# A change to a kernel

A Trainium2 kernel in raw Bass. Each change is traced through the code before it is run; then its result is given, and at the end why.

## The inputs

From the reference program:

~~~python
D_MODEL = 1024
BATCH = 1
SEQ = 256
DEPTH = 2
GRID_W = 64
CTX_LEN = 256
N_MOD = 9
D_FF = 2816
EPS = 1e-6
ROPE_BASE = 10000.0
RET_WIDTH = D_MODEL // 2
RET_HEADS = 4
RET_HEAD_DIM = RET_WIDTH // RET_HEADS
RET_CHUNK = 128
S5_WIDTH = D_MODEL - RET_WIDTH
S5_GROUP = 16
S5_GROUPS = S5_WIDTH // S5_GROUP
S5_STATE = 64
S5_DT_MIN = 0.001
S5_DT_MAX = 0.1
AB_IN_WIDTH = 4 * RET_WIDTH + S5_WIDTH
NA_HEADS = 16
NA_HEAD_DIM = D_MODEL // NA_HEADS
NA_KH_MAX = 8
NA_KW = 16
NA_QBLOCK_W = 16
NA_KSPAN_W = 2 * NA_KW
NEG_INF = -1e30
kernel_name = "hybrid_retention_s5_natten_macaron_dit"
~~~

The reference program's inputs, by name, type and shape:

~~~text
x: float32 [1, 256, 1024]
c: float32 [1, 1024]
ctx: float32 [1, 256, 1024]
c_ctx: float32 [1024]
w_mod: float32 [2, 1024, 9216]
b_mod: float32 [2, 9216]
norm_g: float32 [2, 3, 1024]
ffn_w1: float32 [2, 2, 1024, 5632]
ffn_w2: float32 [2, 2, 2816, 1024]
w_in_ab: float32 [1, 1024, 2560]
w_out_ab: float32 [1, 1024, 1024]
ret_decay_logit: float32 [1, 2, 4]
s5_lam_re: float32 [1, 2, 32, 64]
s5_lam_im: float32 [1, 2, 32, 64]
s5_log_dt: float32 [1, 2, 32]
s5_b_re: float32 [1, 2, 32, 64, 16]
s5_b_im: float32 [1, 2, 32, 64, 16]
s5_c_re: float32 [1, 2, 32, 16, 64]
s5_c_im: float32 [1, 2, 32, 16, 64]
s5_d: float32 [1, 512]
s5_glu_w: float32 [1, 512, 512]
s5_glu_b: float32 [1, 512]
na_w_qkv: float32 [1, 1024, 3072]
na_w_o: float32 [1, 1024, 1024]
na_rpb: float32 [1, 16, 15, 31]
final_g: float32 [1024]
~~~

## The kernel

This version passes the check below. Parts that the changes do not touch are left out, as marked.

~~~python
from contextlib import ExitStack
import numpy as np
import concourse.bass as bass
from concourse import mybir
F32 = mybir.dt.float32
F32R = mybir.dt.float32r
ALU = mybir.AluOpType
ACT = mybir.ActivationFunctionType
AX = mybir.AxisListType
P = 128
D = 1024
KT = D // P
NCTX = 256
NLAT = 256
T = NCTX + NLAT
HALVES = ((0, 0, NCTX), (1, NCTX, T))
FF = 2816
BLOCKS = (12, 10)
N_MOD = 9
# ... lines 20 to 24 left out
CHUNKS = N_MOD * KT
UNITS_MOD = CHUNKS
FIRST_UNITS = KT
# ... lines 28 to 35 left out
BASE, SIZE, ORDER = {}, {}, []
_n = 0
for _name, _count in SEGMENTS:
    BASE[_name], SIZE[_name] = _n, _count
# ... lines 40 to 42 left out
MOD_BESIDE = {"ffn0.up0": (8, 2, 1, 5), "ffn0.down0": (18, 1, 0, 4), "ffn0.up1": (22, 2, 0, 5),
# ... lines 44 to 47 left out
for _name in ORDER:
    if _name in MOD_BESIDE:
        MOD_LOADS[_name] = tuple(_at)
        for _slot in range(MOD_BESIDE[_name][1]):
# ... lines 52 to 58 stand in the diff
KSCALE = float(P) ** -0.5
STATE = ("lre", "lim", "ldt", "k", "r", "t", "dt", "a", "u", "sin", "shalf", "em1", "rad", "cm1", "cos", "nre",
         "wre", "wim", "x0", "x1", "x2", "l0r", "l0i", "l1r", "l1i", "l2r", "l2i", "l3r", "l3i", "l4r", "l4i")
C_IDENT, C_SWAP, C_COS, C_SIN, C_STEP, C_WINDOW = 0, 128, 256, 512, 768, 896
C_END = 960
# ... lines 64 to 90 left out
def weight_tiles(x):
# ... lines 92 to 94 left out
    for f in range(4):
# ... lines 96 to 98 left out
        down = x["ffn_w2"][f // 2, f % 2]
        put(f"ffn{f}.down0", column_tiles(down[:BLOCKS[0] * P], P))
        put(f"ffn{f}.down1", column_tiles(down[BLOCKS[0] * P:], P))
    w_in = column_tiles(x["w_in_ab"][0], 256)
# ... lines 103 to 107 left out
    for n, segment in enumerate(("na_q", "na_k", "na_v")):
# ... lines 109 to 111 left out
def laid_out(x):
    out = {"tiles": weight_tiles(x)}
    out["h"] = np.concatenate([x["ctx"][0], x["x"][0]]).T.reshape(KT, P, T).transpose(1, 0, 2)
    cond = np.stack([x["c_ctx"], x["c"][0]])
# ... lines 116 to 125 stand in the diff
    out["s5_rows"] = np.stack([by_state(a) for a in (x["s5_lam_re"][0], x["s5_lam_im"][0], dt)], 1).reshape(P, 96)
    skip = np.zeros((32, 16, 32), np.float32)
    skip[np.arange(32), :, np.arange(32)] = x["s5_d"][0].reshape(16, 32).T
    out["s5_skip"] = skip.reshape(32, 512)
    b = np.stack([x["s5_b_re"][0], x["s5_b_im"][0]]).reshape(2, 2, 16, 2, 64, 16)
    out["s5_b"] = b.transpose(3, 4, 0, 2, 1, 5).reshape(P, 1024)
# ... lines 132 to 139 left out
def program(nc, i, out):
    with ExitStack() as ctx:
        def sem(name):
            return ctx.enter_context(nc.semaphore(name))
        def sbuf(name, shape, dt=F32, scope=ctx):
            return scope.enter_context(nc.sbuf_tensor(name, shape, dt))
        const = sbuf("const", [P, C_END])
        ones = sbuf("ones", [P, P])
        eps = sbuf("eps", [P, 1])
        mean_c = sbuf("mean_c", [P, 1])
        warm = sbuf("warm", [P, 1])
        std = sbuf("std", [P, 4])
        total = sbuf("total", [P, 4])
        rstd = sbuf("rstd", [P, 4])
        h = sbuf("h", [P, KT, T])
        a_hi = sbuf("a_hi", [P, KT, T], F32R)
        a_lo = sbuf("a_lo", [P, KT, T], F32R)
        w_raw = sbuf("w_raw", [P, 2, 2048])
        w_hi = sbuf("w_hi", [P, 2, 2048], F32R)
        w_lo = sbuf("w_lo", [P, 2, 2048], F32R)
        columns = sbuf("columns", [P, COLUMNS])
        bias_mod, gains, glu_b = columns[:, C_BIAS:C_GAIN], columns[:, C_GAIN:C_GLU], columns[:, C_GLU:C_COND]
        cond = sbuf("cond", [P, 2, D])
        half_pi = sbuf("half_pi", [P, 1])
        magic = sbuf("magic", [P, 1])
        cond_k = sbuf("cond_k", [P, KT, 2])
        modv = sbuf("modv", [P, 2 * CHUNKS, 2])
        mod_acc = sbuf("mod_acc", [P, 2, 2, 2])
        gain = sbuf("gain", [P, 2, KT])
        sq = sbuf("sq", [P, 2, T])
        sq_acc = sbuf("sq_acc", [P, T])
        stat = sbuf("stat", [P, 2 * 2 * 2 * (P + 1)])
        scaled = sbuf("scaled", [P, 2, T])
        normed = sbuf("normed", [P, 2, T])
        gate = sbuf("gate", [P, 2, KT])
# ... lines 175 to 181 stand in the diff
            g_lo = sbuf("g_lo", [P, BLOCKS[0], T], F32R, ffn)
            sil = sbuf("sil", [P, 2, T], F32, ffn)
            gated = sbuf("gated", [P, 2, T], F32, ffn)
            with ExitStack() as mod:
# ... lines 186 to 195 stand in the diff
            us = sbuf("us", [P, 16, P], F32, even)
            qk = sbuf("qk", [P, 8, T], F32, even)
            vtok = sbuf("vtok", [P, 4, 512], F32, even)
# ... lines 199 to 230 left out
        with ExitStack() as na:
            q_t = sbuf("q_t", [P, KT, NLAT], F32, na)
            k_t = sbuf("k_t", [P, KT, T], F32, na)
            v_tok = sbuf("v_tok", [P, 4, D], F32, na)
            prob_t = sbuf("prob_t", [P, 4, T], F32, na)
            diag = sbuf("diag", [P, 4, P], F32, na)
            negmax = sbuf("negmax", [P, UNITS], F32, na)
# ... lines 238 to 244 stand in the diff
        hi_ready, lo_ready = sem("hi_ready"), sem("lo_ready")
# ... lines 246 to 254 stand in the diff
        total_ready, std_ready = sem("total_ready"), sem("std_ready")
        rstd_ready, rstd_spread = sem("rstd_ready"), sem("rstd_spread")
        scaled_ready, a_hi_ready = sem("scaled_ready"), sem("a_hi_ready")
        a_ready, gain_ready = sem("a_ready"), sem("gain_ready")
        g_hi_ready, normed_lat = sem("g_hi_ready"), sem("normed_lat")
        dve_chain = sem("dve_chain")
        final_ready = sem("final_ready")
        s5_sem = {n: sem("s5_" + n) for n in (
# ... lines 263 to 272 left out
        NORM_OF = (0, 2, 3, 5)
        FFN_T0 = (0, 0, 0, NCTX)
        NORM_T0 = (0, 0, 0, 0, 0, NCTX, NCTX)
        AFTER_NORM = ("ffn0.up0", "s5_in", "ffn1.up0", "ffn2.up0", "na_k", "ffn3.up0")
# ... lines 277 to 293 left out
            return 0 if norm == 0 else (KT - 1 if "down" in last_h_tile(norm) else KT - 2)
        def last_h_tile(norm):
            return {1: "ffn0.down1", 2: "ab_out", 3: "ffn1.down1", 4: "ffn2.down1", 5: "na_out", 6: "ffn3.down1"}[norm]
# ... lines 297 to 310 left out
        def early(value, n):
            return isinstance(value, int) and value < n
        def mod_at(segment, it, slot):
            first, per, begin, count = MOD_BESIDE.get(segment, (0, 0, 0, 0))
# ... lines 315 to 325 left out
        def c_products(engine, b, to, x):
            qd = slice(4 * b, 4 * b + 4)
            for n, (p, z) in enumerate(x):
                c = c_in[:, p, qd, :].rearrange("p c (a k) -> p c a k", a=1).broadcast_to([P, 4, 4, 16])
                l = pows[:, z, qd, :].rearrange("p c (n a) -> p c n a", a=1).broadcast_to([P, 4, 4, 16])
                ins = engine.tensor_tensor(to[n].rearrange("p (c n k) -> p c n k", c=4, n=4), c, l, ALU.mult)
            return ins
        def c_combine(engine, b, ri, of, op):
            for g in range(2):
                at = slice(64 * g, 64 * g + 64)
                ins = engine.tensor_tensor(cp[at, b % 2, :, ri, 1:9, 16 * g:16 * g + 16],
# ... lines 337 to 358 left out
                             ).then_inc(na_sem["bias"], 16)
        @block.sync
        def _(sp):
            def fetch_mod(segment, it, slot):
# ... lines 363 to 365 left out
                per, begin = MOD_BESIDE[segment][1:3]
                sp.wait_ge(mod_ready, u if per == 1 or early(it, begin + 1) else u - 1)
                src = i["w_mod"][bass.ds(u, 1)].rearrange("a p c -> (a p) c")
                sp.dma_start(mod_raw[:, slot].rearrange("p a c -> p (a c)"), src).then_inc(mod_in[slot], 16)
            def fetch_weights(n, size, slot):
                if not early(n, 2):
                    sp.wait_ge(lo_ready, n - 1)
                src = i["tiles"][bass.ds(n, 1), :, 0:size].rearrange("a p c -> (a p) c")
                sp.dma_start(w_raw[:, slot, 0:size], src).then_inc(w_in[slot], 16)
# ... lines 375 to 402 stand in the diff
                body(segment, 0, its == 1)
                if segment == "ffn0.down1":
                    sp.wait_ge(mod_ready, 32)
                    sp.dma_start(b_raw[:].rearrange("p n c k -> p (n c k)"), i["s5_b"]).then_inc(s5_sem["loads"], 16)
                    sp.dma_start(c_in[:].rearrange("p n c k -> p (n c k)"), i["s5_c"]).then_inc(s5_sem["loads"], 16)
                if its > 2:
                    with sp.Fori(1, its - 1) as it:
# ... lines 410 to 412 left out
            for k in range(KT):
                sp.wait_ge(final_ready, k + 1)
                sp.dma_start(out[k], out_t[:, k, :]).then_inc(out_stored, 16)
            sp.wait_ge(out_stored, 16 * KT)
        @block.scalar
        def _(act):
            def split_hi(n, size, slot):
                act.wait_ge(w_in[slot], 8 * (n + 2 - slot))
                if not early(n, 2):
                    act.wait_ge(pe_done, n - 1)
                nc.scalar.activation(w_hi[:, slot, 0:size], w_raw[:, slot, 0:size], ACT.Copy).then_inc(hi_ready, 1)
            def up(segment):
                t0 = FFN_T0[int(segment[3])]
                opens = segment in AFTER_NORM
                def finish(it, slot):
                    act.wait_ge(pe_done, BASE[segment] + 2 * it + slot + 1)
                    nc.scalar.activation(sil[:, slot, t0:T], ps[slot][:, 0, t0:T], ACT.Silu).then_inc(sil_ready, 1)
                    act.wait_ge(ps_free[slot], BASE[segment] // 2 + it + 1)
                    g = g_hi[:, bass.ds(2 * it + slot, 1), t0:T].rearrange("p a t -> p (a t)")
                    nc.scalar.activation(g, gated[:, slot, t0:T], ACT.Copy).then_inc(g_hi_ready, 1)
                def body(it, last):
                    for slot in range(2):
                        nxt = width(segment) if not (last and slot) else width(segment_of(BASE[segment] + SIZE[segment]))
                        split_hi(BASE[segment] + 2 * it + slot + 1, nxt, 1 - slot)
                        finish(it, slot)
                if opens:
# ... lines 439 to 463 stand in the diff
                nxt = segment_of(BASE[segment] + SIZE[segment])
                k_norm = NORM_BESIDE.get(segment)
                tiles = SIZE[segment]
                def step(t, slot, first=False):
                    if segment == "ab_out" and t == 0:
                        pass
# ... lines 470 to 494 left out
            def norm(k_norm):
                t0 = NORM_T0[k_norm]
                c0 = t0 // P
                nc.scalar.activation(warm[:], eps[:], ACT.Sqrt)
                for k in range(norm_first(k_norm), KT):
                    square(k_norm, k, k % 2)
                act.wait_ge(total_ready, k_norm + 1)
# ... lines 502 to 518 stand in the diff
                        ins = nc.scalar.activation(a_hi[:, k, b:e], scaled[:, k % 2, b:e], ACT.Identity,
                                                   bias=modv[:, col(k_norm, 0) + k, half:half + 1],
                                                   scale=gain[:, half, k:k + 1])
                    ins.then_inc(a_hi_ready, 1)
# ... lines 523 to 530 stand in the diff
                    act.wait_ge(S["act"], 1)
                    nc.scalar.activation(q_("t"), q_("r"), ACT.Tanh, scale=0.5).then_inc(S["tanh"], 1)
                if t == 1:
                    act.wait_ge(S["act"], 2)
                    nc.scalar.activation(q_("t"), q_("a"), ACT.Tanh, scale=0.5).then_inc(S["tanh"], 1)
                    nc.scalar.activation(q_("sin"), q_("u"), ACT.Sin, scale=TWO_PI).then_inc(S["sin"], 1)
                    nc.scalar.activation(q_("shalf"), q_("u"), ACT.Sin, scale=TWO_PI / 2).then_inc(S["sin"], 1)
# ... lines 538 to 543 left out
            def mixer0():
                S, R = s5_sem, ret_sem
# ... lines 546 to 588 left out
                def scan_rates(pair):
                    if pair >= 2:
                        act.wait_ge(S["scan"], pair - 1)
                    for d in range(2):
                        ins = nc.scalar.activation(rates[:, pair % 2, d, :, 1:P],
                                                   ones[:, 1:P].rearrange("p (a j) -> p a j", a=1).broadcast_to([P, 2, P - 1]), ACT.Copy,
                                                   scale=r4[:, 2 * pair + d:2 * pair + d + 1])
                    ins.then_inc(S["rates"], 1)
                def sines(b):
# ... lines 598 to 601 left out
                    nc.scalar.activation(tcos[:, b % 2], tcos[:, b % 2], ACT.Sin, bias=half_pi[:, 0:1],
                                         scale=-TWO_PI).then_inc(S["tables"], 1)
# ... lines 604 to 699 left out
            def mixer1():
# ... lines 701 to 737 left out
                def high(tile):
                    act.wait_ge(N["o"], 4 * tile + 4)
                    nc.scalar.activation(
                        a_hi[:, tile, NCTX:T].rearrange("p (r c) -> p r c", c=GRID_W),
                        bank[tile % 2][:, 0:NLAT].rearrange("p (r c) -> p r c", c=GRID_W)[:, :, ::-1],
                        ACT.Copy).then_inc(N["hi"], 1)
                exps(0)
                exps(1)
                for j in range(PAIRS):
                    copy_turned(j)
                    if j + 2 < PAIRS:
                        exps(j + 2)
                    if j >= 2 and j % 2 == 0:
# ... lines 751 to 767 stand in the diff
            norm(6)
        @block.vector
        def _(dve):
            chain = [0]
            def link(ins):
                chain[0] += 1
                ins.then_inc(dve_chain, 1)
                dve.wait_ge(dve_chain, chain[0])
            def split_lo(n, size, slot):
                dve.wait_ge(hi_ready, n + 1)
# ... lines 778 to 784 stand in the diff
                        between()
                    if n >= 2:
                        dve.wait_ge(mod_summed, done + n - 1)
                    nc.vector.scalar_tensor_tensor(junk[:, v], raw[:, c], 1.0, cond[:, v], ALU.mult, ALU.mult,
                                                   accum_out=mod_acc[:, acc, c, v:v + 1]).then_inc(mod_summed, 1)
                dve.wait_ge(mod_summed, done + 4)
                at = bass.ds(2 * u, 2)
                nc.vector.tensor_tensor(modv[:, at, :], mod_acc[:, acc],
                                        bias_mod[:, at].rearrange("p (m a) -> p m a", a=1).broadcast_to([P, 2, 2]),
                                        ALU.add).then_inc(mod_ready, 1)
            def mod_beside(segment, it, slot, between):
# ... lines 796 to 799 left out
                begin = MOD_BESIDE[segment][2]
                dve.wait_ge(mod_in[slot], 16 * (MOD_LOADS[segment][slot] + it + 1 - begin))
                mod_unit(u, mod_raw[:, slot], mod_junk, slot, between)
            def up(segment):
                t0 = FFN_T0[int(segment[3])]
                opens = segment in AFTER_NORM
# ... lines 806 to 809 left out
                def low(j, slot):
                    dve.wait_ge(g_hi_ready, g_base(segment) + j + 1)
                    hi, lo = [x[:, bass.ds(j, 1), t0:T].rearrange("p a t -> p (a t)") for x in (g_hi, g_lo)]
# ... lines 813 to 822 left out
                if opens:
                    split_lo(BASE[segment] + 2, width(segment), 0)
                    gating(0, 0)
                    low(0, 0)
# ... lines 827 to 834 stand in the diff
                low(SIZE[segment] - 1, 1)
            def residual(n, slot, at, pair, t0, gated_by=gate):
                dve.wait_ge(pe_done, n + 1)
                for m in range(pair):
                    for half, b, e in halves(t0):
                        ins = nc.vector.scalar_tensor_tensor(
# ... lines 841 to 844 left out
            def down(segment):
# ... lines 846 to 872 left out
            def norm(k_norm):
                t0 = NORM_T0[k_norm]
                g = (k_norm // 3) * 24 + (k_norm % 3) * KT
                dve.wait_ge(mod_ready, (col(k_norm, 1) + KT) // 2)
                for v in range(2):
# ... lines 878 to 886 stand in the diff
                dve.wait_ge(rstd_spread, k_norm + 1)
                scale(0)
                scale(1)
                for k in range(KT):
                    dve.wait_ge(scaled_ready, KT * k_norm + min(k + 2, KT))
                    if t0 == 0:
                        link(nc.vector.tensor_scalar(normed[:, k % 2, 0:NCTX], scaled[:, k % 2, 0:NCTX], gain[:, 0, k:k + 1],
                                                     modv[:, col(k_norm, 0) + k, 0:1], ALU.mult, ALU.add))
                    dve.wait_ge(normed_lat, KT * k_norm + k + 1)
                    nc.vector.tensor_tensor(a_lo[:, k, t0:T], normed[:, k % 2, t0:T], a_hi[:, k, t0:T].bitcast(F32),
                                            ALU.subtract).then_inc(a_ready, 1)
                    if k < KT - 2:
# ... lines 899 to 908 stand in the diff
            def prepare(tile):
                S = s5_sem
                mul, add, sub = ALU.mult, ALU.add, ALU.subtract
                def tt(o, a, b, op):
                    link(nc.vector.tensor_tensor(q_(o), q_(a), q_(b), op))
# ... lines 914 to 1021 left out
            def mixer0():
                S, R = s5_sem, ret_sem
# ... lines 1024 to 1037 left out
                def build_w(b):
# ... lines 1039 to 1046 left out
                    for n, (x, z) in enumerate(((0, 0), (1, 1), (0, 1), (1, 0))):
                        ins = nc.vector.tensor_tensor(o[n], bs[x], ls[z], mul)
# ... lines 1049 to 1052 left out
                    for ri, op in ((0, sub), (1, add)):
                        for g in range(2):
                            at = slice(64 * g, 64 * g + 64)
                            ins = nc.vector.tensor_tensor(wb[at, :, ri, :, 16 * g:16 * g + 16],
# ... lines 1057 to 1126 left out
                def mask(hd):
# ... lines 1128 to 1134 left out
                    for t in range(2):
                        at = d[:, 0, 384 * t:384 * t + P]
                        ins = nc.vector.tensor_tensor(at, at, const[:, C_IDENT:C_IDENT + P], add)
# ... lines 1138 to 1165 left out
                for m in range(4):
                    ins = nc.vector.tensor_tensor(a_lo[:, 4 + m, :], y[:, m, :], a_hi[:, 4 + m, :].bitcast(F32), sub)
# ... lines 1168 to 1210 left out
            def mixer1():
# ... lines 1212 to 1262 left out
                low(PAIRS // 2 - 1)
                pair_down("na_out", 4, NCTX)
# ... lines 1265 to 1288 stand in the diff
            root_mean(6)
            dve.wait_ge(rstd_spread, 7)
            for k in range(KT):
                nc.vector.scalar_tensor_tensor(out_t[:, k, :], h[:, k, NCTX:T], gains[:, 48 + k:49 + k],
                                               ps_sum[:, NCTX:T], ALU.mult, ALU.mult).then_inc(final_ready, 1)
        @block.gpsimd
        def _(pool):
            def add_squares(k_norm):
                t0 = NORM_T0[k_norm]
                pool.wait_ge(sq_summed, KT * k_norm)
                for k in range(1, KT - 2):
# ... lines 1300 to 1302 left out
                    nc.gpsimd.tensor_tensor(sq_acc[:, t0:T], sq[:, 0, t0:T] if k == 1 else sq_acc[:, t0:T],
                                            sq[:, k % 2, t0:T], ALU.add).then_inc(sq_summed, 2 if k == 1 else 1)
            def mixer0():
# ... lines 1306 to 1310 left out
                pool.wait_ge(pe_done, BASE["s5_in"])
                nc.gpsimd.memset(rates[:, :, :, :, 0:1], 0.0)
# ... lines 1313 to 1318 stand in the diff
                if f == 1:
                    mixer0()
                if f == 3:
                    mixer1()
                if f:
                    add_squares(NORM_OF[f])
            add_squares(6)
        @block.tensor
        def _(pe):
            def turn(dst, src, n=P):
                return pe.transpose(dst, src, const[0:n, C_IDENT:C_IDENT + n])
            def three(dst, w, x, start, stop_, before_lo=None):
                pe.matmul(dst, w[1], x[0], start=start, stop=False)
                pe.matmul(dst, w[0], x[0], start=False, stop=False)
                if before_lo:
                    before_lo()
                return pe.matmul(dst, w[0], x[1], start=False, stop=stop_)
            def up(segment):
                t0 = FFN_T0[int(segment[3])]
                def body(it):
                    for slot in range(2):
                        pe.wait_ge(lo_ready, BASE[segment] + 2 * it + slot + 1)
                        pe.wait_ge(ps_free[slot], BASE[segment] // 2 + it)
                        w = [x[:, slot].rearrange("p (k h f) -> p k h f", k=KT, h=2) for x in (w_hi, w_lo)]
                        for k in range(KT):
                            for m in range(2):
                                mm = three(ps[slot][:, m, t0:T], [x[:, k, m] for x in w],
# ... lines 1346 to 1352 stand in the diff
            def down(segment):
                f, b = int(segment[3]), int(segment[-1])
                t0, K = FFN_T0[f], BLOCKS[b]
                g_end = g_base(segment) + K
                with pe.Fori(0, SIZE[segment] // 2) as it:
                    for slot in range(2):
                        pe.wait_ge(lo_ready, BASE[segment] + 2 * it + slot + 1)
                        pe.wait_ge(ps_free[slot], BASE[segment] // 2 + it)
                        pe.wait_ge(g_split, g_end - 2)
                        w = [x[:, slot, 0:K * P].rearrange("p (k f) -> p k f", k=K) for x in (w_hi, w_lo)]
                        for k in range(K):
                            if k == K - 2:
                                pe.wait_ge(g_split, g_end)
                            mm = three(ps[slot][:, 0, t0:T], [x[:, k] for x in w],
                                       (g_hi[:, k, t0:T], g_lo[:, k, t0:T]), k == 0, k == K - 1)
# ... lines 1368 to 1389 stand in the diff
                    mm = pe.matmul(ps_sum[:, t * P:(t + 1) * P], rstd[:, t:t + 1].broadcast_to([P, P]),
                                   const[:, C_IDENT:C_IDENT + P], start=True, stop=True)
                mm.then_inc(rstd_spread, 1)
            def opening(k_norm):
                segment, t0 = AFTER_NORM[k_norm], FFN_T0[int(AFTER_NORM[k_norm][3])] if "ffn" in AFTER_NORM[k_norm] else 0
# ... lines 1395 to 1397 left out
                for slot, k in order:
# ... lines 1399 to 1405 left out
                    for m in range(2):
                        lo = (lambda: pe.wait_ge(a_ready, KT * k_norm + k + 1)) if slot == 0 and m == 0 else None
# ... lines 1408 to 1411 left out
            def mixer0():
                S, R = s5_sem, ret_sem
# ... lines 1414 to 1642 left out
            def mixer1():
# ... lines 1644 to 1691 left out
                        scores_of(j + 2)
                    if j:
                        outputs_of(j - 1)
# ... lines 1695 to 1717 stand in the diff
                if f == 3:
                    mixer1()
                if f:
                    norm(NORM_OF[f])
                    spread(NORM_OF[f])
# ... lines 1723 to 1742 left out
~~~

## The check

Each version is built for the chip and then run in the instruction-level simulator with its race detector on. The run must end, and the outputs must be finite and agree with the reference within bounds. A version can fail by a data race, a semaphore race, a deadlock, NaN or inf, wrong values, a read of memory that it has not written, or a refusal by the build. The simulator fills memory that was never written with NaN and refuses most reads of bytes that still belong to an earlier tile.

## Change 1, to the kernel above

~~~diff
--- before.py
+++ after.py
@@ -52,7 +52,8 @@
             _at[_slot] += MOD_BESIDE[_name][3]
 BIAS_BESIDE = ("na_q", "na_v")
 C_BIAS, C_GAIN, C_GLU, C_COND = 0, 2 * CHUNKS, 2 * CHUNKS + 56, 2 * CHUNKS + 60
-COLUMNS = 2 * CHUNKS + 76
+C_PICK = C_COND + 2 * KT
+COLUMNS = C_PICK + 2
 MAGIC = 1.5 * 2 ** 23
 LN2_HI, LN2_LO = 0.693359375, -2.12194440e-4
 TWO_PI = float(np.nextafter(np.float32(2 * np.pi), np.float32(0)))
@@ -116,10 +117,12 @@
     out["cond"] = np.repeat(cond.reshape(1, 2 * D), P, 0)
     out["columns"] = np.concatenate(
         [by_partition(x["b_mod"]), by_partition(x["norm_g"]), by_partition(x["final_g"]), by_partition(x["s5_glu_b"]),
-         cond.reshape(2, KT, P).transpose(2, 1, 0).reshape(P, 2 * KT)], 1)
+         cond.reshape(2, KT, P).transpose(2, 1, 0).reshape(P, 2 * KT),
+         (np.arange(P)[:, None] % 32 == np.arange(2)).astype(np.float32)], 1)
     out["w_mod"] = (x["w_mod"].transpose(0, 2, 1).reshape(UNITS_MOD, 2, P, D).transpose(0, 2, 1, 3)
                     .reshape(UNITS_MOD, P, 2 * D))
-    out["w_scale"] = x["w_mod"][0][:, D:2 * D].reshape(KT, P, D).transpose(1, 0, 2)
+    out["w_start"] = (x["w_mod"][0][:, 0:2 * D].reshape(KT, P, 2, KT, P).transpose(3, 1, 0, 2, 4)
+                      .reshape(KT, P, KT, 2 * P))
     def by_state(a):
         return a.reshape(2, 16, 2, 64).transpose(2, 3, 1, 0).reshape(P, 32)
     dt = np.repeat(x["s5_log_dt"][0][:, :, None], 64, 2)
@@ -175,7 +178,7 @@
         ps_all = ctx.enter_context(nc.psum_tensor("ps_all", [P, 4, 512], F32))
         ps = [ps_all[:, 2 * n:2 * n + 2] for n in range(2)]
         bank = [ctx.enter_context(nc.psum_tensor(f"bank{n}", [P, 512], F32)) for n in range(4)]
-        ps_mod, ps_sum = bank[2], bank[3]
+        ps_sum = bank[3]
         glu_to = [[ps[0][:, 0, :], ps[0][:, 1, :]], [bank[2][:], bank[0][:]]]
         with ExitStack() as ffn:
             g_hi = sbuf("g_hi", [P, BLOCKS[0], T], F32R, ffn)
@@ -186,10 +189,9 @@
                 mod_raw = sbuf("mod_raw", [P, 2, 2, D], F32, mod)
                 mod_junk = sbuf("mod_junk", [P, 2, D], mybir.dt.bfloat16, mod)
         with ExitStack() as start:
-            start_raw = sbuf("start_raw", [P, FIRST_UNITS // 2, 2, D], F32, start)
-            start_scale = sbuf("start_scale", [P, KT, D], F32, start)
-            start_junk = sbuf("start_junk", [P, 2, D], mybir.dt.bfloat16, start)
-            start_row = sbuf("start_row", [2, D], F32, start)
+            start_w = sbuf("start_w", [P, KT, KT, 2 * P], F32, start)
+            start_row = sbuf("start_row", [P, 2, 2 * P], F32, start)
+            cond_pad = sbuf("cond_pad", [P, KT, 32], F32, start)
         with ExitStack() as end:
             out_t = sbuf("out_t", [P, KT, NLAT], F32, end)
         with ExitStack() as even:
@@ -238,7 +240,7 @@
             rowsum = sbuf("rowsum", [P, UNITS], F32, na)
             recip = sbuf("recip", [P, UNITS], F32, na)
             bias = sbuf("bias", [P, NH, 6, GRID_W], F32, na)
-        const_in, columns_in, h_in, cond_in = sem("const_in"), sem("columns_in"), sem("h_in"), sem("cond_in")
+        const_in, ident_in, columns_in, cond_in = sem("const_in"), sem("ident_in"), sem("columns_in"), sem("cond_in")
         set_done = sem("set_done")
         cond_ready = sem("cond_ready")
         w_in = [sem("w_in0"), sem("w_in1")]
@@ -246,9 +248,11 @@
         pe_done = sem("pe_done")
         ps_free = [sem("ps_free0"), sem("ps_free1")]
         mod_in = [sem("mod_in0"), sem("mod_in1")]
-        start_in = [sem(f"start_in{n}") for n in range(FIRST_UNITS // 2)]
-        scale_in = [sem(f"scale_in{n}") for n in range(4)]
+        h_in = [sem(f"h_in{n}") for n in range(KT // 2)]
+        start_in = [sem(f"start_in{n}") for n in range(KT)]
+        start_even, start_hi, start_lo = sem("start_even"), sem("start_hi"), sem("start_lo")
         start_product, start_copied, start_turned = sem("start_product"), sem("start_copied"), sem("start_turned")
+        start_gain = sem("start_gain")
         mod_summed, mod_ready = sem("mod_summed"), sem("mod_ready")
         sil_ready, g_split = sem("sil_ready"), sem("g_split")
         sq_ready, sq_summed = sem("sq_ready"), sem("sq_summed")
@@ -375,28 +379,30 @@
             def body(segment, it, last):
                 for slot in range(2):
                     n = BASE[segment] + 2 * it + slot
-                    if not (last and slot):
+                    if early(n, 1):
+                        pass
+                    elif not (last and slot):
                         fetch_weights(n + 1, width(segment), 1 - slot)
                     elif segment_of(BASE[segment] + SIZE[segment]):
                         fetch_weights(n + 1, width(segment_of(BASE[segment] + SIZE[segment])), 0)
                     fetch_mod(segment, it, slot)
-            def fetch_start(n):
-                sp.dma_start(start_raw[:, n].rearrange("p a c -> p (a c)"), i["w_mod"][n]).then_inc(start_in[n], 16)
-            def fetch_scale(n):
-                sp.dma_start(start_scale[:, 2 * n:2 * n + 2], i["w_scale"][:, 2 * n:2 * n + 2]).then_inc(scale_in[n], 16)
+            def fetch_start(m):
+                sp.dma_start(start_w[:, m].rearrange("p k c -> p (k c)"), i["w_start"][m].rearrange("p k c -> p (k c)")
+                             ).then_inc(start_in[m], 16)
             sp.dma_start(columns[:], i["columns"]).then_inc(columns_in, 16)
+            fetch_start(0)
+            for n in range(KT // 2):
+                sp.dma_start(h[:, 2 * n:2 * n + 2, :].rearrange("p k t -> p (k t)"),
+                             i["h"][:, 2 * n:2 * n + 2, :].rearrange("p k t -> p (k t)")).then_inc(h_in[n], 16)
+            sp.dma_start(const[:, C_IDENT:C_IDENT + P], i["const"][:, C_IDENT:C_IDENT + P]).then_inc(ident_in, 16)
+            fetch_weights(0, 2048, 0)
+            fetch_start(1)
+            fetch_start(2)
+            fetch_weights(1, 2048, 1)
+            for m in range(3, KT):
+                fetch_start(m)
+            sp.dma_start(const[:, P:C_END], i["const"][:, P:C_END]).then_inc(const_in, 16)
             sp.dma_start(cond[:].rearrange("p v c -> p (v c)"), i["cond"]).then_inc(cond_in, 16)
-            fetch_start(0)
-            fetch_scale(0)
-            sp.dma_start(const[:], i["const"]).then_inc(const_in, 16)
-            fetch_start(1)
-            sp.dma_start(h[:].rearrange("p k t -> p (k t)"), i["h"].rearrange("p k t -> p (k t)")).then_inc(h_in, 16)
-            fetch_scale(1)
-            fetch_start(2)
-            fetch_scale(2)
-            fetch_start(3)
-            fetch_scale(3)
-            fetch_weights(0, 2048, 0)
             for segment in ORDER:
                 mixer_loads(sp, segment)
                 its = SIZE[segment] // 2
@@ -439,25 +445,21 @@
                     split_hi(BASE[segment] + 2, width(segment), 0)
                     finish(0, 0)
                     finish(0, 1)
-                    if segment == "ffn1.up0":
-                        act.wait_ge(cond_in, 32)
+                    if segment in ("ffn0.up0", "ffn1.up0"):
+                        act.wait_ge(cond_in, 16 if segment == "ffn0.up0" else 32)
                         nc.scalar.activation(cond[:], cond[:], ACT.Silu).then_inc(cond_ready, 1)
                 with act.Fori(1 if opens else 0, SIZE[segment] // 2 - 1) as it:
                     body(it, False)
                 body(SIZE[segment] // 2 - 1, True)
             def square(k_norm, k, slot):
                 t0 = NORM_T0[k_norm]
-                if k_norm:
-                    per = 1 if "down" in last_h_tile(k_norm) else 2
-                    if per == 1:
-                        n = (BASE[last_h_tile(k_norm)] + k - slot) // 2
-                    else:
-                        n = (BASE[last_h_tile(k_norm)] + k // 2) // 2
-                    act.wait_ge(ps_free[slot if per == 1 else (k // 2) % 2], n + 1)
+                per = 1 if "down" in last_h_tile(k_norm) else 2
+                if per == 1:
+                    n = (BASE[last_h_tile(k_norm)] + k - slot) // 2
                 else:
-                    act.wait_ge(h_in, 16)
-                if not early(KT * k_norm + k, 2):
-                    act.wait_ge(sq_summed, KT * k_norm + k - 1)
+                    n = (BASE[last_h_tile(k_norm)] + k // 2) // 2
+                act.wait_ge(ps_free[slot if per == 1 else (k // 2) % 2], n + 1)
+                act.wait_ge(sq_summed, KT * k_norm + k - 1)
                 nc.scalar.activation(sq[:, slot, t0:T], h[:, bass.ds(k, 1), t0:T].rearrange("p a t -> p (a t)"),
                                      ACT.Square).then_inc(sq_ready, 1)
             def down(segment):
@@ -502,17 +504,8 @@
                 nc.scalar.activation(std[:, c0:], total[:, c0:], ACT.Sqrt, bias=eps[:, 0:1]).then_inc(std_ready, 1)
                 if k_norm == 6:
                     return
-                n = BASE[AFTER_NORM[k_norm]] + 1
-                if k_norm == 0:
-                    act.wait_ge(start_product, 1)
-                    for m in range(2):
-                        ins = nc.scalar.activation(start_row[:, 512 * m:512 * m + 512], bank[m][0:2, :], ACT.Copy)
-                    ins.then_inc(start_copied, 1)
-                    act.wait_ge(w_in[0], 16)
-                    nc.scalar.activation(w_hi[:, 0, :], w_raw[:, 0, :], ACT.Copy).then_inc(hi_ready, 1)
-                else:
-                    split_hi(n, 2048, 1)
-                act.wait_ge(gain_ready, k_norm + 1)
+                split_hi(BASE[AFTER_NORM[k_norm]] + 1, 2048, 1)
+                act.wait_ge(gain_ready, k_norm)
                 for k in range(KT):
                     act.wait_ge(scaled_ready, KT * k_norm + k + 1)
                     for half, b, e in halves(t0):
@@ -523,8 +516,42 @@
                     nc.scalar.activation(normed[:, k % 2, NCTX:T], scaled[:, k % 2, NCTX:T], ACT.Identity,
                                          bias=modv[:, col(k_norm, 0) + k, 1:2],
                                          scale=gain[:, 1, k:k + 1]).then_inc(normed_lat, 1)
-                    if k_norm == 0 and k == 1:
-                        split_hi(n, 2048, 1)
+            def begin():
+                def start_rows(m):
+                    act.wait_ge(start_product, m + 1)
+                    if m >= 2:
+                        act.wait_ge(start_turned, m - 1)
+                    nc.scalar.activation(start_row[:, m % 2, :], bank[m % 2][:, 0:2 * P], ACT.Copy).then_inc(start_copied, 1)
+                act.wait_ge(columns_in, 16)
+                act.wait_ge(set_done, 6)
+                nc.scalar.activation(cond_pad[:, :, 0:2], columns[:, C_COND:C_PICK].rearrange("p (k v) -> p k v", v=2),
+                                     ACT.Silu).then_inc(cond_ready, 1)
+                nc.scalar.activation(warm[:], eps[:], ACT.Sqrt)
+                for n in range(KT // 2):
+                    act.wait_ge(h_in[n], 16)
+                    if n >= 2:
+                        act.wait_ge(sq_ready, 2 * n - 2)
+                    nc.scalar.activation(scaled[:, n % 2, :], h[:, 2 * n, :], ACT.Square).then_inc(start_even, 1)
+                    if n == 1:
+                        start_rows(0)
+                act.wait_ge(w_in[0], 16)
+                nc.scalar.activation(w_hi[:, 0, 0:1024], w_raw[:, 0, 0:1024], ACT.Copy).then_inc(start_hi, 1)
+                act.wait_ge(total_ready, 1)
+                nc.scalar.activation(std[:], total[:], ACT.Sqrt, bias=eps[:, 0:1]).then_inc(std_ready, 1)
+                nc.scalar.activation(w_hi[:, 0, 1024:2048], w_raw[:, 0, 1024:2048], ACT.Copy).then_inc(hi_ready, 1)
+                for k in range(KT):
+                    act.wait_ge(scaled_ready, k + 1)
+                    act.wait_ge(start_gain, k + 1)
+                    for half, b, e in HALVES:
+                        ins = nc.scalar.activation(a_hi[:, k, b:e], scaled[:, k % 2, b:e], ACT.Identity,
+                                                   bias=modv[:, k, half:half + 1], scale=gain[:, half, k:k + 1])
+                    ins.then_inc(a_hi_ready, 1)
+                    if k < KT - 1:
+                        start_rows(k + 1)
+                    nc.scalar.activation(normed[:, k % 2, NCTX:T], scaled[:, k % 2, NCTX:T], ACT.Identity,
+                                         bias=modv[:, k, 1:2], scale=gain[:, 1, k:k + 1]).then_inc(normed_lat, 1)
+                    if k == 2:
+                        split_hi(1, 2048, 1)
             def prepare(t):
                 S = s5_sem
                 if t == 0:
@@ -751,17 +778,14 @@
                         high(j // 2 - 1)
                 high(PAIRS // 2 - 1)
                 down("na_out")
-            act.wait_ge(columns_in, 16)
-            nc.scalar.activation(cond_k[:].rearrange("p k v -> p (k v)"), columns[:, C_COND:COLUMNS], ACT.Silu).then_inc(cond_ready, 1)
-            act.wait_ge(cond_in, 16)
-            nc.scalar.activation(cond[:], cond[:], ACT.Silu).then_inc(cond_ready, 1)
-            act.wait_ge(set_done, 5)
+            begin()
             for f in range(4):
                 if f == 1:
                     mixer0()
                 if f == 3:
                     mixer1()
-                norm(NORM_OF[f])
+                if f:
+                    norm(NORM_OF[f])
                 for b in range(2):
                     up(f"ffn{f}.up{b}")
                     down(f"ffn{f}.down{b}")
@@ -778,7 +802,7 @@
                 nc.vector.tensor_tensor(w_lo[:, slot, 0:size], w_raw[:, slot, 0:size],
                                         w_hi[:, slot, 0:size].bitcast(F32), ALU.subtract).then_inc(lo_ready, 1)
             def mod_unit(u, raw, junk, acc, between=None):
-                done = 4 * u if early(u, FIRST_UNITS // 2) else 4 * (u - FIRST_UNITS // 2)
+                done = 4 * (u - FIRST_UNITS)
                 for n in range(4):
                     c, v = n // 2, n % 2
                     if between and n == 2:
@@ -827,8 +851,8 @@
                     gating(0, 1)
                 else:
                     body(0, False)
-                if segment == "ffn1.up0":
-                    dve.wait_ge(cond_ready, 3)
+                if segment in ("ffn0.up0", "ffn1.up0"):
+                    dve.wait_ge(cond_ready, 2 if segment == "ffn0.up0" else 3)
                 with dve.Fori(1, SIZE[segment] // 2 - 1) as it:
                     body(it, False)
                 body(SIZE[segment] // 2 - 1, True)
@@ -878,9 +902,8 @@
                     ins = nc.vector.scalar_tensor_tensor(gain[:, v, :], modv[:, col(k_norm, 1):col(k_norm, 1) + KT, v], 1.0,
                                                          gains[:, g:g + KT], ALU.add, ALU.mult)
                 ins.then_inc(gain_ready, 1)
-                dve.wait_ge(gain_ready, k_norm + 1)
-                if k_norm:
-                    root_mean(k_norm)
+                dve.wait_ge(gain_ready, k_norm)
+                root_mean(k_norm)
                 def scale(k):
                     nc.vector.tensor_tensor(scaled[:, k % 2, t0:T], h[:, k, t0:T], ps_sum[:, t0:T],
                                             ALU.mult).then_inc(scaled_ready, 1)
@@ -899,10 +922,51 @@
                         scale(k + 2)
                     if k == 1:
                         split_lo(BASE[AFTER_NORM[k_norm]] + 1, 2048, 1)
+            def begin():
+                def scale(k):
+                    nc.vector.tensor_tensor(scaled[:, k % 2, :], h[:, k, :], ps_sum[:], ALU.mult).then_inc(scaled_ready, 1)
+                for n in range(KT // 2):
+                    dve.wait_ge(h_in[n], 16)
+                    link(nc.vector.tensor_tensor(normed[:, n % 2, :], h[:, 2 * n + 1, :], h[:, 2 * n + 1, :], ALU.mult))
+                    dve.wait_ge(start_even, n + 1)
+                    if n >= 2:
+                        dve.wait_ge(sq_summed, 2 * n - 2)
+                    nc.vector.tensor_tensor(sq[:, n % 2, :], scaled[:, n % 2, :], normed[:, n % 2, :], ALU.add).then_inc(sq_ready, 2)
+                root_mean(0)
+                dve.wait_ge(start_hi, 1)
+                nc.vector.tensor_tensor(w_lo[:, 0, 0:1024], w_raw[:, 0, 0:1024], w_hi[:, 0, 0:1024].bitcast(F32),
+                                        ALU.subtract).then_inc(start_lo, 1)
+                dve.wait_ge(rstd_spread, 1)
+                scale(0)
+                scale(1)
+                dve.wait_ge(columns_in, 16)
+                for k in range(KT):
+                    dve.wait_ge(start_turned, k + 1)
+                    nc.vector.tensor_tensor(modv[:, k:k + KT + 1:KT, :], bank[k % 2][:, 2 * P:2 * P + 4].rearrange("p (s v) -> p s v", v=2),
+                                            bias_mod[:, k:k + KT + 1:KT].rearrange("p (s a) -> p s a", a=1).broadcast_to([P, 2, 2]),
+                                            ALU.add).then_inc(mod_ready, 1)
+                    dve.wait_ge(mod_ready, k + 1)
+                    nc.vector.tensor_scalar(gain[:, :, k], modv[:, KT + k, :], 1.0, gains[:, k:k + 1],
+                                            ALU.add, ALU.mult).then_inc(start_gain, 1)
+                    dve.wait_ge(start_gain, k + 1)
+                    dve.wait_ge(scaled_ready, min(k + 2, KT))
+                    link(nc.vector.tensor_scalar(normed[:, k % 2, 0:NCTX], scaled[:, k % 2, 0:NCTX], gain[:, 0, k:k + 1],
+                                                 modv[:, k, 0:1], ALU.mult, ALU.add))
+                    dve.wait_ge(normed_lat, k + 1)
+                    nc.vector.tensor_tensor(a_lo[:, k, :], normed[:, k % 2, :], a_hi[:, k, :].bitcast(F32),
+                                            ALU.subtract).then_inc(a_ready, 1)
+                    if k < KT - 2:
+                        scale(k + 2)
+                    if k == 0:
+                        dve.wait_ge(hi_ready, 1)
+                        nc.vector.tensor_tensor(w_lo[:, 0, 1024:2048], w_raw[:, 0, 1024:2048], w_hi[:, 0, 1024:2048].bitcast(F32),
+                                                ALU.subtract).then_inc(lo_ready, 1)
+                    if k == 2:
+                        split_lo(1, 2048, 1)
             def root_mean(k_norm):
                 t0 = NORM_T0[k_norm]
                 dve.wait_ge(sq_summed, KT * (k_norm + 1))
-                parts = ps_sum[:, 0:4 * (3 if k_norm else KT)].rearrange("p (n t) -> p t n", t=4)
+                parts = ps_sum[:, 0:4 * (3 if k_norm else KT // 2)].rearrange("p (n t) -> p t n", t=4)
                 nc.vector.tensor_reduce(total[:, t0 // P:], parts[:, t0 // P:], AX.X, ALU.add).then_inc(total_ready, 1)
                 dve.wait_ge(std_ready, k_norm + 1)
                 nc.vector.reciprocal(rstd[:, t0 // P:], std[:, t0 // P:]).then_inc(rstd_ready, 1)
@@ -1265,24 +1329,14 @@
             nc.vector.memset(ones[:], 1.0).then_inc(set_done, 1)
             nc.vector.memset(mean_c[:], 1.0 / D).then_inc(set_done, 1)
             nc.vector.memset(eps[:], EPS).then_inc(set_done, 1)
-            dve.wait_ge(columns_in, 16)
-            dve.wait_ge(cond_ready, 2)
-            for u in range(FIRST_UNITS // 2):
-                dve.wait_ge(start_in[u], 16)
-                mod_unit(u, start_raw[:, u], start_junk, u % 2)
-                if u == 2:
-                    root_mean(0)
-            dve.wait_ge(start_turned, 1)
-            nc.vector.tensor_tensor(modv[:, KT:2 * KT, :], ps_mod[:, 0:2 * KT].rearrange("p (m v) -> p m v", v=2),
-                                    bias_mod[:, KT:2 * KT].rearrange("p (m a) -> p m a", a=1).broadcast_to([P, KT, 2]),
-                                    ALU.add).then_inc(mod_ready, FIRST_UNITS // 2)
-            split_lo(0, 2048, 0)
+            begin()
             for f in range(4):
                 if f == 1:
                     mixer0()
                 if f == 3:
                     mixer1()
-                norm(NORM_OF[f])
+                if f:
+                    norm(NORM_OF[f])
                 for b in range(2):
                     up(f"ffn{f}.up{b}")
                     down(f"ffn{f}.down{b}")
@@ -1313,6 +1367,7 @@
                 nc.gpsimd.memset(wb[:].rearrange("p a b c d -> p (a b c d)"), 0.0).then_inc(S["pads"], 1)
             def mixer1():
                 add_squares(4)
+            nc.gpsimd.memset(cond_pad[:].rearrange("p k c -> p (k c)"), 0.0).then_inc(set_done, 1)
             nc.gpsimd.memset(half_pi[:], float(np.pi / 2)).then_inc(set_done, 1)
             nc.gpsimd.memset(magic[:], MAGIC).then_inc(set_done, 1)
             for f in range(4):
@@ -1346,7 +1401,7 @@
                                            (a_hi[:, k, t0:T], a_lo[:, k, t0:T]), k == 0, k == KT - 1)
                         mm.then_inc(pe_done, 1)
                 opens = segment in AFTER_NORM
-                if opens:
+                if opens and AFTER_NORM.index(segment):
                     opening(AFTER_NORM.index(segment))
                 with pe.Fori(1 if opens else 0, SIZE[segment] // 2) as it:
                     body(it)
@@ -1368,22 +1423,70 @@
                         mm.then_inc(pe_done, 1)
             def norm(k_norm):
                 t0 = NORM_T0[k_norm]
-                blocks = range(t0 // P, T // P)
-                def sums(src, n):
-                    for t in blocks:
-                        mm = pe.matmul(ps_sum[:, 4 * n + t:4 * n + t + 1], src[:, t * P:(t + 1) * P], mean_c[:],
-                                       start=True, stop=True)
-                    return mm
-                if k_norm == 0:
+                pe.wait_ge(sq_summed, KT * k_norm + KT - 2)
+                sums(sq_acc, 0, t0)
+                for k in (KT - 2, KT - 1):
+                    pe.wait_ge(sq_ready, KT * k_norm + k + 1)
+                    sums(sq[:, k % 2], k - KT + 3, t0).then_inc(sq_summed, 1)
+            def sums(src, n, t0):
+                for t in range(t0 // P, T // P):
+                    mm = pe.matmul(ps_sum[:, 4 * n + t:4 * n + t + 1], src[:, t * P:(t + 1) * P], mean_c[:],
+                                   start=True, stop=True)
+                return mm
+            def begin():
+                def start_products(m):
+                    pe.wait_ge(start_in[m], 16)
+                    if m >= 2:
+                        pe.wait_ge(start_copied, m - 1)
+                        pe.wait_ge(mod_ready, m - 1)
                     for k in range(KT):
-                        pe.wait_ge(sq_ready, k + 1)
-                        sums(sq[:, k % 2], k).then_inc(sq_summed, 1)
-                else:
-                    pe.wait_ge(sq_summed, KT * k_norm + KT - 2)
-                    sums(sq_acc, 0)
-                    for k in (KT - 2, KT - 1):
-                        pe.wait_ge(sq_ready, KT * k_norm + k + 1)
-                        sums(sq[:, k % 2], k - KT + 3).then_inc(sq_summed, 1)
+                        q = k % 4
+                        mm = pe.matmul(bank[m % 2][32 * q:32 * q + 32, 0:2 * P], cond_pad[:, k, :], start_w[:, m, k, :],
+                                       start=(k < 4), stop=(k >= 4))
+                    mm.then_inc(start_product, 1)
+                def start_turn(m):
+                    pe.wait_ge(start_copied, m + 1)
+                    for s in range(2):
+                        mm = pe.matmul(bank[m % 2][:, 2 * P + 2 * s:2 * P + 2 * s + 2], start_row[:, m % 2, s * P:(s + 1) * P],
+                                       columns[:, C_PICK:C_PICK + 2], start=True, stop=True)
+                    mm.then_inc(start_turned, 1)
+                def first_products(slot, k):
+                    if slot == 0:
+                        if k == 0:
+                            pe.wait_ge(start_lo, 1)
+                        if k == 4:
+                            pe.wait_ge(lo_ready, 1)
+                        pe.wait_ge(a_hi_ready, k + 1)
+                    elif k == 0:
+                        pe.wait_ge(lo_ready, 2)
+                    w = [x[:, slot].rearrange("p (k h f) -> p k h f", k=KT, h=2) for x in (w_hi, w_lo)]
+                    for m in range(2):
+                        lo = (lambda: pe.wait_ge(a_ready, k + 1)) if slot == 0 and m == 0 else None
+                        mm = three(ps[slot][:, m, :], [x[:, k, m] for x in w], (a_hi[:, k, :], a_lo[:, k, :]),
+                                   k == 0, k == KT - 1, lo)
+                    if k == KT - 1:
+                        mm.then_inc(pe_done, 1)
+                pe.wait_ge(set_done, 6)
+                pe.wait_ge(cond_ready, 1)
+                start_products(0)
+                for n in range(KT // 2):
+                    pe.wait_ge(sq_ready, 2 * n + 2)
+                    sums(sq[:, n % 2], n, 0).then_inc(sq_summed, 2)
+                start_turn(0)
+                pe.wait_ge(ident_in, 16)
+                spread(0)
+                start_products(1)
+                for k in range(KT):
+                    first_products(0, k)
+                    if k < KT - 1:
+                        start_turn(k + 1)
+                    if 2 <= k < KT - 1:
+                        first_products(1, k - 2)
+                    if k < KT - 2:
+                        start_products(k + 2)
+                for k in range(5, KT):
+                    first_products(1, k)
+                pe.wait_ge(const_in, 16)
             def spread(k_norm):
                 pe.wait_ge(rstd_ready, k_norm + 1)
                 for t in range(NORM_T0[k_norm] // P, T // P):
@@ -1695,23 +1798,7 @@
                 outputs_of(PAIRS - 1)
                 for j in range(4):
                     pair_tile("na_out", j, 8, 0, lambda k: pe.wait_ge(N["mix"], k + 1) if j == 0 else None, NCTX)
-            pe.wait_ge(set_done, 5)
-            pe.wait_ge(cond_ready, 1)
-            for k in range(KT):
-                if k % 2 == 0:
-                    pe.wait_ge(scale_in[k // 2], 16)
-                for n in range(2):
-                    mm = pe.matmul(bank[n][0:2, :], cond_k[:, k, :], start_scale[:, k, 512 * n:512 * n + 512],
-                                   start=(k == 0), stop=(k == KT - 1))
-                if k == 3:
-                    norm(0)
-            mm.then_inc(start_product, 1)
-            pe.wait_ge(const_in, 16)
-            pe.wait_ge(start_copied, 1)
-            for m in range(KT):
-                mm = turn(ps_mod[:, 2 * m:2 * m + 2], start_row[:, m * P:(m + 1) * P], 2)
-            mm.then_inc(start_turned, 1)
-            spread(0)
+            begin()
             for f in range(4):
                 if f == 1:
                     mixer0()
~~~

### Trace

1. The hunks, in order.
- Constants and host layout: `columns` gains two pick columns. `w_scale` becomes `w_start`, [8, 128, 8, 256].
- PSUM and SBUF: `ps_mod` goes. The `start` scope now holds `start_w`, `start_row` and `cond_pad`.
- Semaphores: `ident_in`, four `h_in`, `start_even`, `start_hi`, `start_lo` and `start_gain` are new, and `start_in` goes from four to eight.
- Sync queue: new load order; no fetch of tile 1 from `body` at n = 0.
- Scalar: `begin()` replaces norm 0, the Silu of `cond` moves into ffn0.up0, and the `gain_ready` count drops by one.
- Vector: `begin()`, `mod_unit` counts from FIRST_UNITS, and `root_mean` sums 4 parts for norm 0.
- Pool: memset of `cond_pad`, with a `set_done` increment.
- Tensor: `begin()` with `start_products`, `start_turn` and `first_products`; `opening` is skipped for ffn0.

2. New product, operands. `bank[m % 2][32*q:32*q+32, 0:256]` takes a 32-column stationary `cond_pad[:, k, :]` with q = k % 4. Output starts 0/32/64/96 are legal column tiles. k = 0..3 start and k = 4..7 stop, so each quadrant gets one starting and one adding matmul. The Trainium skill (PSUM page) makes the cleared zone the bank times the written quadrants, so the quadrants do not disturb each other. All 128 rows of the copied block are written, because `cond_pad` has 32 columns, 30 of them zero.

`start_turn` contracts 128 partitions against picks p % 32 == v, which sums the four quadrants into [128, 2] for s = 0 and 1. The second start clears bits, not the data of the first. Values are right.

3. `set_done`: vector gives 3 (ones, mean_c, eps) and pool gives 3 (`cond_pad`, half_pi, magic), so 6. Scalar waits 6 before writing `cond_pad[:, :, 0:2]`; tensor waits 6 and `cond_ready` 1. Closed.

4. Squares. Scalar writes `scaled[:, n % 2]`; for n = 2 it waits `sq_ready` 2 (pair 0 added), for n = 3, 4. Vector waits `start_even` n+1, and before reusing `sq` waits `sq_summed` 2n-2: 2 at n = 2, 4 at n = 3. The total is 8, which `root_mean(0)` awaits. `ps_sum[:, 0:16]` is fully written by four sums of four columns.

5. Could the main loop deadlock?
- k = 0: `first_products(0, 0)` needs `a_ready` 1. That needs `normed_lat` 1, behind `start_rows(1)`, which needs `start_product` 2; `start_products(1)` is issued before the loop.
- k = 3: `a_ready` 4 needs `start_rows(4)`, hence `start_product` 5, issued at the end of tensor's k = 2. That waits `start_copied` 3 and `mod_ready` 3, both available.
- k = 2: `first_products(1, 0)` needs `lo_ready` 2, which vector gives after `a_lo(2)` and scalar's `split_hi(1)`.
- k = 7: no `start_rows(8)`; `start_turn(7)` was at k = 6.
No cycle appears.

6. Banks 0 and 1. `start_products(m)` waits `start_copied` m-1 and `mod_ready` m-1, so scalar's copy and vector's read of product m-2 are done. `start_row[m % 2]` is rewritten after `start_turned` m-1. `scaled[k % 2]` is rewritten after `normed_lat` k+1. Closed.

7. Weight tile 0. `start_lo` covers columns 0:1024, i.e. k = 0..3 at 256 each; k = 4 waits `lo_ready` 1. Closed.

8. Overlay. `ffn` and `start` are sibling scopes, so both begin at one base. In `ffn`: `g_hi` 24576 B, `g_lo` 24576, `sil` 4096 and `gated` 4096, so `mod_raw` starts at 57344. Slot 0 is 2·1024·4 = 8192 B: 57344 to 65536. In `start`: `start_w` is 8 blocks of 8·256·4 = 8192 B, so `start_w[:, 7]` is 57344 to 65536, exactly `mod_raw` slot 0. `start_row` and `cond_pad` (65536 to 68608) lie in slot 1.

The `start` total is 68608 B against 73728 before, so no space problem.

9. `sil`, at 49152, overlays `start_w[:, 6]`. Its first write waits `pe_done` 1, given by `first_products(0, 7)`. Tensor issues that after every `start_products`, and the skill's TensorE page states that matmuls complete in program order. Closed. `gated` and `g_hi` follow `sil`.

10. What orders the first fetch into `mod_raw` slot 0 after the reads of `start_w[:, 7]`? MOD_BESIDE["ffn0.up0"] is (8, 2, 1, 5), so unit 8 goes to slot 0 at trip 1; the next segment's first, 18, fits 10 units. Trip 1 lies inside `with sp.Fori(1, its - 1) as it:`, where `it` is no Python int, so `early(it, begin + 1)` is false. per is 2, so the wait is `mod_ready >= u - 1` = 7.

Lines 363 to 365 and 410 to 412 are left out; the printed wait is the only one shown before this DMA. The weight waits ahead of it on the queue are `lo_ready` 1 and 2, met around k = 2.

11. In the old code `mod_ready` went 1, 2, 3, 4 and then rose by `FIRST_UNITS // 2` = 4 at once, so 7 meant 8. Now vector adds 1 per k, and 7 means that only `modv` for k = 6 is written. That needs `start_turned` 7, from `start_turn(6)`.

Tensor at k = 5 issues `first_products(0, 5)`, `start_turn(6)`, `first_products(1, 3)`, `start_products(7)`. The last reads `start_w[:, 7]` and waits on `start_in[7]`, `start_copied` 6 and `mod_ready` 6; none of these makes `mod_ready` 7 wait for it.

12. Can vector really reach 7 first? `first_products(0, 5)` waits `a_ready` 6, so vector has finished `a_lo(5)` before `start_turn(6)` and has at most `scale(7)` left. It then adds `modv` for k = 6. Tensor meanwhile has six 512-column matmuls before `start_products(7)` begins. Sync may therefore issue the slot 0 DMA while block 7 is still to be read. No chain from these reads to the DMA exists on any schedule.

13. Slot 1: u = 9 waits `mod_ready` 8, which needs `start_turned` 8, after all products, row copies and turns. Safe. Only slot 0 is exposed.

14. Remaining counts. `mod_unit` begins at 0 for u = 8, matching the removed start units. `cond_ready` is 1 from `begin`, 2 at ffn0.up0 and 3 at ffn1.up0, as vector waits. `gain_ready` is k_norm for norms from 2 on, as far as the printed norms show: a sequence 1 to 5 needs the norms numbered 2, 3, 5 and the unprinted 1 and 4.

15. Forecast: the arithmetic, PSUM use and waits of `begin` hold. The DMA into `mod_raw` slot 0 and tensor's reads of `start_w[:, 7]` share 8192 bytes per partition with nothing ordering them, because `mod_ready` 7 is now met one unit too early. The race detector should report that first; wrong values would be only its consequence.

Verdict before the run: it fails with a data race (chance of passing: 6 in 100).

### Result

The version failed with a data race.

~~~text
RaceCondition: Single-core race (core 0)
WRITE(mod_raw) without proper synchronization with prior op READ(start_w) which is PE instruction #151, but this WRITE is only synchronized with PE instructions through #144. The current op is SDMA packets on HWDGE queue of SP (qSPDynamicHW) engines 0,1,2,3,4,5,6,7,8,9,10,11,12,13,14,15 (#20 on engine 0).
Prior Instruction I-6837 :  PE Matmult wait:S[mod_ready]>=6 out=[dt.float32@bank1_set:[[512, 32], [1, 256]]] in=[dt.float32@start_w_set+14336:[[16384, 128], [1, 256]], dt.float32@cond_pad_set:[[256, 128], [1, 32]]] start_tensor_calc=True stop_tensor_calc=False tile_size=(128, 32) tile_position=(0, 0) 
Current Instruction I-100 :  SP DMACopy out=[dt.float32@mod_raw_set:[[4096, 128], [1, 2048]], R64[SP_bcreg0_lo:SP_bcreg0_hi]] in=[dt.float32@in_w_mod_set:R[SP_tmp_98][[2048, 128], [1, 2048]], R64[SP_bcreg0_lo:SP_bcreg0_hi]] queue=qSPDynamicHW mode=Copy oob_is_err=True cce_op=AluOpType.bypass single_packet=False ant_dge_precooked=True  update:S[mod_in0]+=16
~~~

## Trying a fix

Steps 10 to 12 found this: I-6837 reads `start_w[:, 7]` behind `mod_ready` 6, while I-100 writes `mod_raw` slot 0, for unit 8, after only `mod_ready` 7. PE is covered through #144, and #151 is open. `start_product` 8 ends those reads, so the sync queue has to wait for it.

~~~diff
--- before.py
+++ after.py
@@ -408,4 +408,6 @@
                 its = SIZE[segment] // 2
                 body(segment, 0, its == 1)
+                if segment == "ffn0.up0":
+                    sp.wait_ge(start_product, KT)
                 if segment == "ffn0.down1":
                     sp.wait_ge(mod_ready, 32)
~~~

Trip 1 now starts after the last product of block 7, which also follows `start_in[7]`, so both the reads and the load of `start_w[:, 7]` precede the DMA. All loads that tensor needs for `start_product` 8, tile 1 included, are issued earlier on the queue, so no cycle arises. Slot 1 still waits `mod_ready` 8, after the last turn. The remaining risk is a second fault hidden behind this one, perhaps in left-out lines. Chance of passing: 80 in 100.

The patched version passed the check.

The pass confirms that the wait on `start_product` 8 removes the reported race without a deadlock; the patched version was not run on a chip. The patch cures the fault. Standing ahead of the loop, it also holds back the weight load of tile 3, which otherwise waits only for `lo_ready` 2, so that overlap is given up. A wait inside `fetch_mod` for this segment, directly before the DMA, would spare that load; that form was not run.

## Why change 1 failed

A wait orders only what its count implies. In the passing kernel `mod_ready` rose by `FIRST_UNITS // 2` = 4 at once, after `start_turned`, so 7 meant 8 and every read of the start weights was over. Now 7 follows `start_turn(6)` alone, which tensor issues before `start_products(7)`.

The count of `start_product` stands on the matmuls themselves, which complete in program order.

A chip has the same unordered overwrite, which the skill calls a real hazard; actual corruption there was not run.

The trace in hindsight. Steps 10 to 12 decided it and hold: the wait of 7, the `mod_ready` steps of 1 replacing the jump of 4, and the issue order at k = 5. Recounted, 57344 to 65536 holds for both `mod_raw` slot 0 and `start_w[:, 7]`, and the totals 68608 and 73728 hold.

The message settles step 10's open point, although lines 363 to 365 and 410 to 412 are left out: no wait ahead of the DMA orders it after PE instruction #151. Step 14 rested partly on unprinted norms 1 and 4. The patched version, which only adds one wait, passed, so no second fault showed in the simulator.

To carry over. When a change splits a bulk semaphore increment into single steps, recheck each wait below the full count that leaned on the jump, especially a DMA into a buffer overlaying one whose last block is still to be read.
